# A change to a kernel

A Trainium2 kernel in raw Bass. Each change is traced through the code before it is run; then its result is given, and at the end why.

## The inputs

From the reference program:

~~~python
D_MODEL = 2048
BATCH = 1
SEQ = 256
DEPTH = 2
CHUNK = 64
N_MIXERS = 2
N_ATTN_LAYERS = (DEPTH + 1) // 2
N_SGU_LAYERS = DEPTH // 2
HEAD_DIM = 64
N_HEADS = D_MODEL // HEAD_DIM
N_KV_HEADS = 4
GROUP = N_HEADS // N_KV_HEADS
Q_WIDTH = N_HEADS * HEAD_DIM
KV_WIDTH = N_KV_HEADS * HEAD_DIM
QKV_WIDTH = Q_WIDTH + 2 * KV_WIDTH
WINDOW = 128
WINDOW_CHUNKS = WINDOW // CHUNK
BAND = WINDOW_CHUNKS * CHUNK
ROT_DIM = HEAD_DIM // 4
ROPE_THETA = 500000.0
NEG_INF = -1e30
SGU_BLOCK = 128
SGU_WIDTH = D_MODEL
SGU_GROUPS = 8
SGU_GROUP_DIM = SGU_WIDTH // SGU_GROUPS
D_FF = 4 * D_MODEL
NORM_EPS = 1e-6
POS_OFFSET_MAX = 65536
kernel_name = "hybrid_swa_sink_gmlp_trunk"
_drawn_inputs = setup_inputs
def setup_inputs(seed: int = 0) -> dict:
    key = jax.random.key(seed)
    ks = jax.random.split(key, 16)
    f32 = jnp.float32
    x = jax.random.normal(ks[0], (BATCH, SEQ, D_MODEL), f32)
    offsets = jax.random.randint(ks[1], (BATCH, 1), 0, POS_OFFSET_MAX, dtype=jnp.int32)
    positions = offsets + jnp.arange(SEQ, dtype=jnp.int32)[None, :]
    norm_gains = 1.0 + 0.05 * jax.random.normal(ks[2], (DEPTH, 4, D_MODEL), f32)
    attn_w_qkv = jax.random.normal(ks[3], (N_ATTN_LAYERS, D_MODEL, QKV_WIDTH), f32) * D_MODEL ** -0.5
    attn_w_o = jax.random.normal(ks[4], (N_ATTN_LAYERS, Q_WIDTH, D_MODEL), f32) * Q_WIDTH ** -0.5
    attn_sinks = jax.random.normal(ks[5], (N_ATTN_LAYERS, N_HEADS), f32)
    sgu_w_in = jax.random.normal(ks[6], (N_SGU_LAYERS, D_MODEL, 2 * SGU_WIDTH), f32) * D_MODEL ** -0.5
    sgu_ln_g = 1.0 + 0.05 * jax.random.normal(ks[7], (N_SGU_LAYERS, SGU_WIDTH), f32)
    sgu_ln_b = 0.02 * jax.random.normal(ks[8], (N_SGU_LAYERS, SGU_WIDTH), f32)
    sgu_w_s = jax.random.normal(ks[9], (N_SGU_LAYERS, SGU_GROUPS, SGU_BLOCK, SGU_BLOCK), f32) * SGU_BLOCK ** -0.5
    sgu_b_s = 0.1 * jax.random.normal(ks[10], (N_SGU_LAYERS, SGU_GROUPS, SGU_BLOCK), f32)
    sgu_w_out = jax.random.normal(ks[11], (N_SGU_LAYERS, SGU_WIDTH, D_MODEL), f32) * SGU_WIDTH ** -0.5
    mlp_w_up = jax.random.normal(ks[12], (DEPTH, D_MODEL, D_FF), f32) * D_MODEL ** -0.5
    mlp_w_down = jax.random.normal(ks[13], (DEPTH, D_FF, D_MODEL), f32) * D_FF ** -0.5
    return {"x": x, "positions": positions, "norm_gains": norm_gains,
            "attn_w_qkv": attn_w_qkv, "attn_w_o": attn_w_o, "attn_sinks": attn_sinks,
            "sgu_w_in": sgu_w_in, "sgu_ln_g": sgu_ln_g, "sgu_ln_b": sgu_ln_b,
            "sgu_w_s": sgu_w_s, "sgu_b_s": sgu_b_s, "sgu_w_out": sgu_w_out,
            "mlp_w_up": mlp_w_up, "mlp_w_down": mlp_w_down}
def setup_inputs(seed=0):
    import zlib
    import numpy as np
    out = dict(_drawn_inputs(seed))
    spreads = {}
    factors = {'attn_sinks': 6.809, 'sgu_ln_b': 5.769}
    for name, (base, spread) in spreads.items():
        noise = np.random.default_rng([zlib.crc32(name.encode()), seed]).standard_normal(out[name].shape)
        drawn = base * np.exp(spread * noise) if base else spread * noise
        out[name] = __import__('jax').numpy.asarray(drawn.astype(out[name].dtype))
    for name, factor in factors.items():
        out[name] = (out[name] * factor).astype(out[name].dtype)
    return out
~~~

## The kernel

This version passes the check below. Parts that the changes do not touch are left out, as marked.

~~~python
import math
from contextlib import ExitStack, contextmanager
import numpy as np
import concourse.bass as bass
from concourse import mybir
F32 = mybir.dt.float32
F32R = mybir.dt.float32r
I32 = mybir.dt.int32
ALU = mybir.AluOpType
ACT = mybir.ActivationFunctionType
AX_X = mybir.AxisListType.X
P = 128
SEQ = 256
TOK = SEQ // P
D = 2048
KB = D // P
COL = 512
NB = D // COL
SLAB_KB = 2
# ... lines 20 to 25 left out
HEADS, HD, KVH = 32, 64, 4
GROUP = HEADS // KVH
PAIRED = GROUP // 2
CHUNK = 64
# ... lines 30 to 38 left out
B_KV, B_Q, B_WO = 0, 1, 5
# ... lines 40 to 54 left out
class Chain:
    def __init__(self, eng, sem):
        self.eng, self.sem, self.n = eng, sem, 0
    def link(self, ins):
        self.n = self.n + 1
        ins.then_inc(self.sem, 1)
        self.eng.wait_ge(self.sem, self.n)
    @contextmanager
    def loop(self, start, end, links):
        before = self.n
# ... lines 65 to 68 left out
def trunk(nc, x, positions, gains, w_qkv, w_o, sinks, w_in, ln_g, ln_b, w_s, b_s, w_out, w_up, w_down, out):
    ctx = ExitStack()
    with ctx:
        def sb(name, shape, dt=F32):
            return ctx.enter_context(nc.sbuf_tensor(name, shape, dt))
        def bank(name):
            return ctx.enter_context(nc.psum_tensor(name, [P, COL], F32))
        def sem(name):
            return ctx.enter_context(nc.semaphore(name))
        h = sb("h", [P, TOK, D])
        y = sb("y", [P, TOK, D])
        a_hi = sb("a_hi", [P, KB, SEQ], F32R)
        a_lo = sb("a_lo", [P, KB, SEQ], F32R)
        b_hi = sb("b_hi", [P, KB, SEQ], F32R)
        b_lo = sb("b_lo", [P, KB, SEQ], F32R)
        w_raw = sb("w_raw", [P, RAW_SLOTS, SLAB])
        w_hi = sb("w_hi", [P, SLOTS, SLAB], F32R)
        w_lo = sb("w_lo", [P, SLOTS, SLAB], F32R)
        gain = sb("gain", [P, D])
        s = sb("s", [P, TOK, COL])
        work = sb("work", [P, 3072])
        ident = sb("ident", [P, P])
        gain_rows = sb("gain_rows", [P, P])
        gain_cols = sb("gain_cols", [P, 8 * KB])
        warm = sb("warm", [P, 1])
        bs_rows = sb("bs_rows", [SG, P])
        bs_cols = sb("bs_cols", [P, SG])
        ssq = sb("ssq", [P, TOK, NB])
        pre_ssq = sb("pre_ssq", [P, 2, TOK])
        sum_sq = sb("sum_sq", [P, TOK])
        mean_sq = sb("mean_sq", [P, TOK])
# ... lines 100 to 106 stand in the diff
        turns = sb("turns", [P, 2, TOK, HALF])
# ... lines 108 to 114 stand in the diff
        sink_arg = sb("sink_arg", [P, 2, PAIRED])
        sink_exp = sb("sink_exp", [P, 2, PAIRED])
        p_sum = sb("p_sum", [P, 2, PAIRED])
        den = sb("den", [P, 2, PAIRED])
        r_den = sb("r_den", [P, 2, PAIRED])
        stats = sb("stats", [P, TOK, NB, 6])
        moments = sb("moments", [P, TOK, 2])
        yf = y[:, :, :].rearrange("p t n -> p (t n)")
        k_sb = yf[:, 0:1024].rearrange("p (t n) -> p t n", t=TOK)
        kT = yf[:, 1024:2048].rearrange("p (g n) -> p g n", g=KVH)
        qT = yf[:, 2048:3072].rearrange("p (c h n) -> p c h n", c=4, h=PAIRED)
        k_cur = yf[:, 3072:3072 + SEQ]
        probs = [buf[:, 0:1024].rearrange("p (b n) -> p b n", b=2) for buf in (work, gain)]
        pT = work[:, 1024:2048].rearrange("p (b n) -> p b n", b=2)
        v_band = work[:, 2048:2816].rearrange("p (v n) -> p v n", v=3)
        v_cur = work[:, 2816:3008].rearrange("p (v n) -> p v n", v=3)
        ws_raw = s[:, :, :].rearrange("p t (g n) -> p (t g) n", n=P)
        lnb = work[:, 0:D]
        wsT = work[:, D:D + SG * P].rearrange("p (g n) -> p g n", g=SG)
        acc = [bank("acc0"), bank("acc1")]
        tb = [bank("t0"), bank("t1")]
        scores = ctx.enter_context(nc.psum_tensor("scores", [P, 2, COL], F32))
        sc = [scores[:, 0, :], scores[:, 1, :]]
        ob = [bank("o0"), bank("o1")]
        junk = ob[1]
        x_landed = [sem(f"x_landed{i}") for i in range(UNITS)]
        gains_landed = sem("gains_landed")
        pos_landed = sem("pos_landed")
        sinks_landed = sem("sinks_landed")
        ws_landed = sem("ws_landed")
        row_landed = [sem(f"row_landed{i}") for i in range(6)]
# ... lines 146 to 151 stand in the diff
        half_done = sem("half_done")
        acc_free = sem("acc_free")
        t_filled = sem("t_filled")
        t_hi = sem("t_hi")
        t_lo = sem("t_lo")
        h_ready = sem("h_ready")
        squared = sem("squared")
        y_squared = sem("y_squared")
        y_scaled = sem("y_scaled")
        norm_sum = sem("norm_sum")
        norm_mean = sem("norm_mean")
        norm_root = sem("norm_root")
        norm_done = sem("norm_done")
        small_filled = sem("small_filled")
        small_copied = sem("small_copied")
# ... lines 167 to 193 left out
        def at_least(eng, sem_, value):
            if not isinstance(value, int) or value > 0:
                eng.wait_ge(sem_, value)
# ... lines 197 to 201 left out
        def keys(c):
            return (CHUNK, 0) if c == 0 else (2 * CHUNK, (c - 1) * CHUNK)
# ... lines 204 to 207 left out
        def _(sp):
            def load_x(n):
                pair, t = UNIT[n]
                f = slice(pair * COL, (pair + 1) * COL)
                sp.dma_start(h[:, t, f], x[0].rearrange("(t p) n -> p t n", p=P)[:, t, f]).then_inc(x_landed[n], 16)
            def load_block(blk, w, col, kb0=0, slabs=range(2 * PAIRS)):
                rows = w.rearrange("(k p) n -> p k n", p=P)
                for i in slabs:
                    at_least(sp, lo_made, blk * (2 * PAIRS) + (i + 1 - RAW_SLOTS))
# ... lines 217 to 230 left out
            with sp.Fori(0, NB) as j:
                load_block(j + B_Q, w_qkv[0], j * COL)
# ... lines 233 to 242 left out
            for n in range(UNITS):
                t, c = n // NB, n % NB
                f = slice(c * COL, (c + 1) * COL)
# ... lines 246 to 249 left out
        def _(pool):
            nc.gpsimd.memset(ident[:, :], 0.0).then_inc(consts_made, 1)
            pool.wait_ge(consts_made, 1)
            nc.gpsimd.affine_select(out=ident[:, :], in_=ident[:, :], compare_op=ALU.not_equal, fill=1.0,
# ... lines 254 to 257 left out
            def load_row(n, dst, row):
                pool.dma_start(dst, row.partition_broadcast(P)).then_inc(row_landed[n], 16)
            pool.wait_ge(pt_filled, 2 * KVH)
            load_row(0, gain[:, :], gains[0, 1])
            pool.dma_start(bs_rows[:, :], b_s[0]).then_inc(ws_landed, 16)
            pool.wait_ge(y_scaled, 2 * NB)
            load_row(1, gain[:, :], gains[0, 3])
            load_row(3, lnb, ln_b[0])
            nc.gpsimd.memset(wsT[CHUNK:P, :, 0:CHUNK], 0.0).then_inc(ws_masked, 1)
            pool.wait_ge(y_scaled, 4 * NB)
            pool.wait_ge(h_ready, 2 * UNITS)
            load_row(2, gain[:, :], ln_g[0])
            pool.dma_start(ws_raw, w_s[0].rearrange("g i j -> i g j")).then_inc(ws_landed, 16)
            pool.wait_ge(normed, 2 * NB)
            load_row(4, gain[:, :], gains[1, 1])
            pool.wait_ge(y_scaled, 6 * NB)
# ... lines 274 to 282 stand in the diff
                    kb = i * SLAB_KB + k
# ... lines 284 to 292 stand in the diff
                elif i == 2 * PAIRS - 1:
                    last.then_inc(half_done, 1)
            def multiply(blk, x_hi, x_lo, pair, t, between=None):
                multiply_slab(blk, x_hi, x_lo, 2 * pair, t)
                if between:
                    between()
                multiply_slab(blk, x_hi, x_lo, 2 * pair + 1, t)
            def transpose_s(t, use, ready, count):
                pe.wait_ge(ready, count)
                at_least(pe, t_lo, (use - 1) * 4)
                for k in range(4):
                    last = nc.tensor.transpose(tb[t][:, k * P:(k + 1) * P], s[:, t, k * P:(k + 1) * P], ident[:, :])
                last.then_inc(t_filled, 1)
            def transpose_unit(n, use0, first_layer=False):
                pair, t = UNIT[n]
                if first_layer:
                    pe.wait_ge(x_landed[n], 16)
                else:
                    pe.wait_ge(h_ready, h_base[0] + n + 1)
                at_least(pe, t_lo, (use0 + n - 1) * 4)
                for k in range(4):
                    f = (4 * pair + k) * P
                    last = nc.tensor.transpose(tb[n % 2][:, k * P:(k + 1) * P], h[:, t, f:f + P], ident[:, :])
                last.then_inc(t_filled, 1)
            def last_block(blk, use0=None):
                for pair in (0, 1):
                    for t in range(TOK):
                        multiply(blk, b_hi, b_lo, pair, t)
                for t in range(TOK):
                    for i in range(4, 8):
                        if t == 1 and i == 7 and use0 is not None:
                            transpose_unit(0, use0)
# ... lines 325 to 339 stand in the diff
            h_base = [0]
            def plain_block(blk, x_hi, x_lo, hooks=None, between=None):
                for pair in range(PAIRS):
                    for half in range(TOK):
                        multiply(blk, x_hi, x_lo, pair, half, (between or {}).get((pair, half)))
                        for step in (hooks or {}).get((pair, half), ()):
                            step()
            def transpose_q(g, t):
                pe.wait_ge(rotated, g * TOK + (t + 2))
                for hp in range(PAIRED):
                    last = nc.tensor.transpose(tb[t][:, hp * P:(hp + 1) * P], s[:, t, hp * P:(hp + 1) * P],
                                               ident[:, :])
                last.then_inc(qt_filled, 1)
            def score(g, half):
                if half == 0:
                    pe.wait_ge(qt_copied_act, g + 1)
# ... lines 356 to 359 left out
                for i in range(2):
                    c = 2 * half + i
                    nk, k0 = keys(c)
                    for e in range(2):
                        for a in range(2):
                            row = slice(e * HD, (e + 1) * HD)
# ... lines 366 to 369 left out
            def transpose_p(g, half):
                pe.wait_ge(probs_made, g * 2 + (half + 1))
                for i in (1, 0):
                    nk, _ = keys(2 * half + i)
                    for m in range(PAIRED):
                        last = nc.tensor.transpose(tb[i][0:nk, m * P:(m + 1) * P],
                                                   probs[half][:, i, m * P:m * P + nk], ident[:, :])
                last.then_inc(pt_filled, 1)
            def weigh_v(g, half):
                pe.wait_ge(pt_copied, g * 2 + (half + 1))
                at_least(pe, o_lo, g * 2 + half)
                for i in (1, 0):
                    c = 2 * half + i
                    nk, _ = keys(c)
                    for e in range(2):
                        last = nc.tensor.matmul(ob[i][e * HD:(e + 1) * HD, 0:256], lhsT=v_cur[0:nk, (0, 0, 1, 2)[c], :],
                                                rhs=pT[0:nk, i, e * 256:(e + 1) * 256], start=True, stop=True)
                last.then_inc(o_filled, 1)
            def attend(blk, g, x_hi, x_lo, in_o=False):
# ... lines 389 to 398 left out
                if in_o:
                    steps[2, 1] += [lambda: pe.wait_ge(o_lo, 2 * KVH - 1)]
                    between[3, 0] = lambda: weigh_v(g, 1)
                    steps[3, 0] = [lambda: pe.wait_ge(o_lo, 2 * KVH)]
                plain_block(blk, x_hi, x_lo, steps, between)
            def mlp(base, layer, use0, then):
# ... lines 405 to 409 left out
                def quarter(q, blk, first, then=None, last=False):
                    if first:
                        first_block(blk, use0)
                    else:
                        plain_block(blk, a_hi, a_lo)
                    with pe.Fori(1, NB) as j:
                        plain_block(blk + j, a_hi, a_lo, both(q, j - 1))
                    down(q, blk + NB, 0, both(q, NB - 1))
                    with pe.Fori(1, NB - 1 if last else NB) as j:
                        down(q, blk + (NB + j), j, None)
                    if last:
                        last_block(blk + 2 * NB - 1, then)
                def down(q, blk, j, hooks):
                    for pair in range(PAIRS):
                        if hooks and pair == PAIRS - 1:
                            pe.wait_ge(t_lo, q * (8 * NB) + 4 * (use0 + UNITS + 2 * NB))
                        for half in range(TOK):
                            multiply(blk, b_hi, b_lo, pair, half)
                            for step in (hooks or {}).get((pair, half), ()):
                                step()
                quarter(0, base, True)
# ... lines 431 to 439 stand in the diff
                for g in range(KVH):
                    last = nc.tensor.transpose(tb[t][:, g * P:(g + 1) * P], k_sb[:, t, g * P:(g + 1) * P],
                                               ident[:, :])
                last.then_inc(kt_filled, 1)
            plain_block(B_Q, a_hi, a_lo, {(1, 0): [lambda: transpose_k(0)], (1, 1): [lambda: transpose_k(1)]})
            pe.wait_ge(kt_copied, 2)
            with pe.Fori(0, KVH - 1) as g:
                attend(g + (B_Q + 1), g, a_hi, a_lo)
            pe.wait_ge(o_lo, 2 * (KVH - 1))
            attend(B_WO, KVH - 1, b_hi, b_lo, in_o=True)
            with pe.Fori(1, NB - 1) as j:
                plain_block(j + B_WO, b_hi, b_lo)
            last_block(B_WO + NB - 1, UNITS)
            mlp(B_MLP0, 0, UNITS, T_V)
            first_block(B_V, T_V)
            with pe.Fori(1, NB) as j:
                plain_block(j + B_V, a_hi, a_lo)
            def transpose_ws():
                pe.wait_ge(ws_landed, 32)
                for g in range(SG):
                    last = nc.tensor.transpose(sc[g // 4][:, (g % 4) * P:(g % 4 + 1) * P], ws_raw[:, g, :],
                                               ident[:, :])
                last.then_inc(small_filled, 1)
                nc.tensor.transpose(ob[0][:, 0:SG], bs_rows[:, :], ident[0:SG, 0:SG]).then_inc(small_filled, 1)
            def gate(c):
                for t in range(TOK):
                    pe.wait_ge(normed, 2 * c + t + 1)
                    at_least(pe, gates_ready, 2 * (c - 1) + t + 1)
                    for i in range(2):
                        g = 2 * c + i
                        last = nc.tensor.matmul(sc[t][:, i * SGD:(i + 1) * SGD], lhsT=wsT[:, g, :],
                                                rhs=y[:, t, g * SGD:(g + 1) * SGD], start=True, stop=True)
                    last.then_inc(gates_made, 1)
            def first_gates():
                pe.wait_ge(small_copied, 4)
                pe.wait_ge(ws_masked, 1)
                gate(0)
            plain_block(B_U, a_hi, a_lo, {
# ... lines 478 to 481 left out
            with pe.Fori(1, NB) as j:
                plain_block(j + B_U, a_hi, a_lo, {(0, 0): [lambda: u_to_b(j - 1, 0)],
# ... lines 484 to 486 left out
            plain_block(B_OUT, b_hi, b_lo, {(0, 0): [lambda: u_to_b(NB - 1, 0)],
                                            (0, 1): [lambda: u_to_b(NB - 1, 1)],
                                            (2, 1): [gated_ready]})
            with pe.Fori(1, NB - 1) as j:
                plain_block(j + B_OUT, b_hi, b_lo)
# ... lines 492 to 494 left out
        def _(act):
            def split_slab(blk, i):
                act.wait_ge(slab_landed[i % RAW_SLOTS],
                            blk * (32 * PAIRS // RAW_SLOTS) + 16 * (i // RAW_SLOTS + 1))
                at_least(act, slab_used, blk * (2 * PAIRS) + (i + 1 - SLOTS))
                nc.scalar.activation(w_hi[:, i % SLOTS, :], w_raw[:, i % RAW_SLOTS, :], ACT.Copy).then_inc(hi_made, 1)
# ... lines 501 to 503 left out
            def split_next(blk, *slabs):
                for i in slabs:
                    if not (isinstance(blk, int) and blk == BLOCKS - 1 and i + 2 * LEAD >= 2 * PAIRS):
# ... lines 507 to 509 left out
            def split_unit(n, use0, norm):
                pair, t = UNIT[n]
                act.wait_ge(t_filled, use0 + n + 1)
                for k in range(4):
                    kb = 4 * pair + k
                    last = nc.scalar.activation(a_hi[:, kb, t * P:(t + 1) * P], tb[n % 2][:, k * P:(k + 1) * P],
                                                ACT.Copy, scale=gain_cols[:, norm * KB + kb:norm * KB + kb + 1])
                last.then_inc(t_hi, 1)
            def split_s(t, use, kb0):
                act.wait_ge(t_filled, use + 1)
                nc.scalar.activation(b_hi[:, bass.ds(kb0, 4), t * P:(t + 1) * P],
                                     tb[t][:, :].rearrange("p (k n) -> p k n", k=4), ACT.Copy).then_inc(t_hi, 1)
            def take_root(tok=slice(0, TOK)):
                norms[0] += 1
                act.wait_ge(norm_mean, norms[0])
                nc.scalar.activation(root[:, tok], mean_sq[:, tok], ACT.Sqrt).then_inc(norm_root, 1)
            norms = [0]
            def square_h(t, part):
                f = slice(part * D // 2, (part + 1) * D // 2)
                nc.scalar.activation(b_hi[:, 8 * part + 4 * t:8 * part + 4 * t + 4, :].rearrange("p k n -> p (k n)"),
                                     h[:, t, f], ACT.Square, accum_out=pre_ssq[:, part, t:t + 1]).then_inc(norm_sum, 1)
            def first_block(blk, use0, norm, evac, layer0=False):
                h0 = h_seen[0]
                h_seen[0] += 0 if layer0 else UNITS
                def square(t, part):
                    if layer0:
                        for pair in (2 * part, 2 * part + 1):
                            act.wait_ge(x_landed[UNIT.index((pair, t))], 16)
                    else:
                        act.wait_ge(h_ready, h0 + UNIT.index((2 * part + 1, t)) + 1)
                    square_h(t, part)
                if layer0:
                    split_unit(0, use0, norm)
                    split_slabs(0, 0)
                    split_unit(1, use0, norm)
                    split_slabs(0, 1)
# ... lines 546 to 551 stand in the diff
                if layer0:
                    split_ahead(blk, 0)
                split_unit(4, use0, norm)
                if not layer0:
                    split_next(blk, 0)
                square(0, 0)
                split_unit(5, use0, norm)
                split_next(blk, 2 if layer0 else 1)
                square(1, 0)
                split_unit(6, use0, norm)
                split_next(blk, 3 if layer0 else 2)
                square(0, 1)
                split_unit(7, use0, norm)
                square(1, 1)
                if not layer0:
                    split_next(blk, 3)
# ... lines 568 to 574 left out
            def read_out(blk, t, dst, func):
                product_done(act, blk, t)
                return nc.scalar.activation(dst, acc[t][:, :], func, scale=r_in[:, t:t + 1])
            def square_y(blk, j, t, n):
                act.wait_ge(acc_free, blk * 2 + (t + 1))
                at_least(act, y_squared, j * TOK + (n + t))
# ... lines 581 to 588 left out
            def last_block(blk, n, then=None):
# ... lines 590 to 592 left out
                take_root(slice(0, 1))
# ... lines 594 to 597 left out
                take_root(slice(1, 2))
            def mlp(base, layer, use0, n, then):
                def up_tile(blk, t):
                    read_out(blk, t, s[:, t, :], ACT.Relu).then_inc(acc_free, 1)
                    act.wait_ge(acc_free, blk * 2 + (t + 1))
# ... lines 603 to 623 left out
                    up_splits(q, NB - 1)
                    for pair in range(1, PAIRS):
                        split_ahead(blk + NB, pair)
                    if last:
                        for t in range(TOK):
                            square_y(blk + NB, 0, t, n)
                    if last:
                        with act.Fori(1, NB - 1) as j:
                            product_to_y(blk + NB, j, n)
                        last_block(blk + 2 * NB - 1, n, then)
                    else:
                        with act.Fori(1, NB) as j:
                            product_to_y(blk + NB, j)
                quarter(0, base, True, False)
                with act.Fori(1, QUARTERS - 1) as q:
# ... lines 639 to 662 stand in the diff
            nc.scalar.activation(sincos[:, :, :, :], red[:, :, :, :], ACT.Sin).then_inc(sincos_made, 1)
            def q_evac(blk, t):
                read_out(blk, t, s[:, t, :], ACT.Copy).then_inc(acc_free, 1)
            split_ahead(B_Q, 0)
            split_ahead(B_Q, 1)
            for t in range(TOK):
                act.wait_ge(kt_filled, t + 1)
                nc.scalar.activation(kT[:, :, t * P:(t + 1) * P],
                                     tb[t][:, :].rearrange("p (g n) -> p g n", g=KVH), ACT.Copy
                                     ).then_inc(kt_copied, 1)
            for pair in range(2, PAIRS):
                split_ahead(B_Q, pair)
            for t in range(TOK):
                q_evac(B_Q, t)
            def copy_qT(g):
                act.wait_ge(qt_filled, g * 2 + 1)
                nc.scalar.activation(qT[:, 0:2, :, :].rearrange("p c h n -> p h c n"),
                                     tb[0][:, :].rearrange("p (h c n) -> p h c n", h=PAIRED, c=2), ACT.Copy
                                     ).then_inc(qt_copied_act, 1)
            def exponentials(g, half):
                act.wait_ge(max_made, g * 2 + (half + 1))
                for i in range(2):
                    nk, _ = keys(2 * half + i)
                    for m in range(PAIRED):
                        e, a = m // 2, m % 2
                        nc.scalar.activation(probs[half][:, i, m * P:m * P + nk],
                                             scores[:, e, (2 * i + a) * P:(2 * i + a) * P + nk], ACT.Exp,
                                             bias=neg_max[:, i, m:m + 1], scale=SCALE,
                                             accum_out=p_sum[:, i, m:m + 1])
                nc.scalar.activation(sink_exp[:, :, :], sink_arg[:, :, :], ACT.Exp).then_inc(exp_made, 1)
            def copy_pT(g, half):
                act.wait_ge(pt_filled, g * 2 + (half + 1))
                for i in range(2):
                    nk, _ = keys(2 * half + i)
                    last = nc.scalar.activation(pT[0:nk, i, :], tb[i][0:nk, :], ACT.Copy)
                last.then_inc(pt_copied, 1)
            def split_o(g, half):
                act.wait_ge(o_filled, g * 2 + (half + 1))
                for i in range(2):
                    c = 2 * half + i
                    last = nc.scalar.activation(b_hi[:, bass.ds(g * PAIRED, PAIRED), c * CHUNK:(c + 1) * CHUNK],
                                                ob[i][:, 0:256].rearrange("p (h n) -> p h n", h=PAIRED), ACT.Copy)
# ... lines 705 to 721 left out
            with act.Fori(0, KVH - 1) as g:
                attend(g + (B_Q + 1), g, True)
            attend(B_WO, KVH - 1, False)
            for t in range(TOK):
                square_y(B_WO, 0, t, 0)
            nc.scalar.activation(warm[:, :], ident[:, 0:1], ACT.Sqrt)
# ... lines 728 to 731 left out
            def v_tile(j, t):
                read_out(j + B_V, t, y[:, t, bass.ds(j * COL, COL)], ACT.Gelu_apprx_tanh).then_inc(acc_free, 1)
# ... lines 734 to 741 left out
            def u_evac(j):
                for t in range(TOK):
                    read_out(j + B_U, t, s[:, t, :], ACT.Gelu_apprx_tanh).then_inc(acc_free, 1)
            split_ahead(B_U, 0)
            take_root()
            act.wait_ge(small_filled, 2)
            for i in range(2):
                full = sc[i][:, :].rearrange("p (g n) -> p g n", g=4)
                nc.scalar.activation(wsT[0:CHUNK, 4 * i:4 * i + 4, :], full[0:CHUNK], ACT.Copy)
                nc.scalar.activation(wsT[CHUNK:P, 4 * i:4 * i + 4, CHUNK:P], full[CHUNK:P, :, CHUNK:P],
                                     ACT.Copy).then_inc(small_copied, 1)
            act.wait_ge(small_filled, 3)
            nc.scalar.activation(bs_cols[:, :], ob[0][:, 0:SG], ACT.Copy).then_inc(small_copied, 1)
# ... lines 755 to 771 left out
            nc.scalar.activation(warm[:, :], ident[:, 0:1], ACT.Sqrt)
# ... lines 773 to 777 left out
        def _(dve):
            chain = Chain(dve, dve_chain)
            link = chain.link
# ... lines 781 to 788 left out
            def split_next(blk, *slabs):
                for i in slabs:
                    if not (isinstance(blk, int) and blk == BLOCKS - 1 and i + 2 * LEAD >= 2 * PAIRS):
# ... lines 792 to 794 left out
            def split_unit(n, use0, norm):
                pair, t = UNIT[n]
                dve.wait_ge(t_hi, use0 + n + 1)
                for k in range(4):
                    kb = 4 * pair + k
                    tok = slice(t * P, (t + 1) * P)
                    nc.vector.scalar_tensor_tensor(
                        out=a_lo[:, kb, tok], in0=tb[n % 2][:, k * P:(k + 1) * P],
                        scalar=gain_cols[:, norm * KB + kb:norm * KB + kb + 1],
                        in1=a_hi[:, kb, tok].bitcast(F32), op0=ALU.mult, op1=ALU.subtract).then_inc(t_lo, 1)
            def split_s(t, use, kb0):
                dve.wait_ge(t_hi, use + 1)
                at = (slice(None), bass.ds(kb0, 4), slice(t * P, (t + 1) * P))
                nc.vector.tensor_tensor(b_lo[at], tb[t][:, :].rearrange("p (k n) -> p k n", k=4),
                                        b_hi[at].bitcast(F32), ALU.subtract).then_inc(t_lo, 4)
            def update_h(n, done=h_ready):
                pair, t = UNIT[n]
                f = slice(pair * COL, (pair + 1) * COL)
                last = pair == NB - 1
                nc.vector.scalar_tensor_tensor(out=h[:, t, f], in0=s[:, t, :] if last else y[:, t, f],
                                               scalar=r_out[:, t:t + 1],
                                               in1=h[:, t, f], op0=ALU.mult, op1=ALU.add).then_inc(done, 1)
            def mean(tok=slice(0, TOK)):
                norms[0] += 1
                nc.vector.tensor_scalar(mean_sq[:, tok], sum_sq[:, tok], 1.0 / D, EPS, ALU.mult, ALU.add
                                        ).then_inc(norm_mean, 1)
            def inverse(dst, tok=slice(0, TOK)):
                dve.wait_ge(norm_root, norms[0])
                nc.vector.reciprocal(dst[:, tok], root[:, tok]).then_inc(norm_done, 1)
            def first_block(blk, use0, norm, layer0=False):
# ... lines 825 to 856 left out
                link(nc.vector.tensor_tensor(sum_sq[:, :], pre_ssq[:, 0, :], pre_ssq[:, 1, :], ALU.add))
                mean()
                inverse(r_in)
# ... lines 860 to 863 left out
            def tile_to_y(blk, j, add, t):
                dst = y[:, t, bass.ds(j * COL, COL)]
                product_done(dve, blk, t)
                if add:
                    nc.vector.tensor_tensor(dst, acc[t][:, :], dst, ALU.add).then_inc(acc_free, 1)
                else:
                    nc.vector.tensor_copy(dst, acc[t][:, :]).then_inc(acc_free, 1)
# ... lines 871 to 873 left out
            def scale_y(j, t, n):
                dst = y[:, t, bass.ds(j * COL, COL)]
                dve.wait_ge(y_squared, j * TOK + (n + t + 1))
                nc.vector.tensor_tensor(dst, dst, gain[:, bass.ds(j * COL, COL)], ALU.mult).then_inc(y_scaled, 1)
            def scale_to_s(blk, t):
                dve.wait_ge(acc_free, 2 * blk + t + 1)
                nc.vector.tensor_tensor(s[:, t, :], y[:, t, D - COL:D], gain[:, D - COL:D], ALU.mult
# ... lines 881 to 888 left out
            def finish_y(blk0, add, n, then=None):
# ... lines 890 to 894 left out
                for t in range(TOK):
                    tok = slice(t, t + 1)
# ... lines 897 to 904 left out
                    link(nc.vector.tensor_reduce(sum_sq[:, tok], ssq[:, t, :], AX_X, ALU.add))
                    mean(tok)
                    if t == 1 and then:
                        scale_to_s(blk, t)
                    inverse(r_out, tok)
# ... lines 910 to 915 left out
            def mlp(base, layer, use0, n, then):
# ... lines 917 to 930 left out
                    split_ahead(blk + NB, 0)
                    up_splits(q, NB - 1)
                    for pair in range(1, PAIRS):
                        split_ahead(blk + NB, pair)
                    to_y(blk + NB, 0, not first)
                    if last:
                        for t in range(TOK):
                            scale_y(0, t, n)
                        finish_y(blk + NB, True, n, then)
                    else:
                        with dve.Fori(1, NB) as j:
                            product_to_y(blk + NB, j, not first)
                quarter(0, base, True, False)
                with dve.Fori(1, QUARTERS - 1) as q:
                    quarter(q, q * (2 * NB) + base, False, False)
# ... lines 946 to 954 stand in the diff
                for i in range(2):
                    last = nc.vector.tensor_scalar(turns[:, i], ang[:, :, :], 1.0 / TWO_PI, 0.25 * i, ALU.mult, ALU.add)
                link(last)
                link(nc.vector.tensor_scalar(turns[:, :, :, :], turns[:, :, :, :], ROUNDER, None, ALU.add))
                link(nc.vector.tensor_scalar(turns[:, :, :, :], turns[:, :, :, :], ROUNDER, None, ALU.subtract))
                for n, part in enumerate((PI_1, PI_2, PI_3)):
                    for i in range(2):
                        last = nc.vector.scalar_tensor_tensor(
                            out=red[:, i], in0=turns[:, i], scalar=-part, in1=ang[:, :, :] if n == 0 else red[:, i],
                            op0=ALU.mult, op1=ALU.add)
                    link(last)
# ... lines 966 to 974 stand in the diff
                t1, t2 = x[:, :, :, 0:HALF], x[:, :, :, HALF:ROT]
                n = tiles.stop - tiles.start
                sin, cos = (sincos[:, i, tiles].unsqueeze(2).to_broadcast([P, n, heads, HALF]) for i in range(2))
                part = [rot[:, i, tiles, 0:heads, :] for i in range(4)]
                nc.vector.tensor_tensor(part[0], t1, cos, ALU.mult)
                nc.vector.tensor_tensor(part[1], t2, sin, ALU.mult)
                nc.vector.tensor_tensor(part[2], t2, cos, ALU.mult)
                link(nc.vector.tensor_tensor(part[3], t1, sin, ALU.mult))
                nc.vector.tensor_tensor(t1, part[0], part[1], ALU.subtract)
                nc.vector.tensor_tensor(t2, part[2], part[3], ALU.add).then_inc(rotated, 1)
            dve.wait_ge(sincos_made, 1)
            dve.wait_ge(qkv_evac, 2)
            rotate(k_sb.rearrange("p t (h d) -> p t h d", h=GROUP), slice(0, TOK), GROUP)
            split_ahead(B_Q, 0)
            dve.wait_ge(acc_free, 2 * B_KV + 2)
            nc.vector.tensor_copy(v_band[0:CHUNK, 1, :], v_band[CHUNK:P, 0, :])
            link(nc.vector.tensor_copy(v_band[CHUNK:P, 1, :], v_band[0:CHUNK, 2, :]))
            for pair in range(1, PAIRS):
                split_ahead(B_Q, pair)
            def rotate_q(blk, t):
                dve.wait_ge(acc_free, blk * 2 + (t + 1))
# ... lines 996 to 1001 stand in the diff
            def copy_qT(g):
                dve.wait_ge(qt_filled, g * 2 + 2)
                nc.vector.tensor_copy(qT[:, 2:4, :, :].rearrange("p c h n -> p h c n"),
                                      tb[1][:, :].rearrange("p (h c n) -> p h c n", h=PAIRED, c=2)
                                      ).then_inc(qt_copied_dve, 1)
            def row_max(g, half):
                sink = neg_sink[:, bass.ds(g, 1), :, :].rearrange("p g e a -> p g (e a)").to_broadcast([P, 2, PAIRED])
                dve.wait_ge(scores_made, g * 2 + (half + 1))
                for i in range(2):
                    nk, _ = keys(2 * half + i)
                    rows = scores[:, :, 2 * i * P:(2 * i + 2) * P].rearrange("p e (a n) -> p e a n", a=2)[:, :, :, 0:nk]
                    last = nc.vector.tensor_reduce(mx[:, i, :].rearrange("p (e a) -> p e a", e=2), rows, AX_X, ALU.max)
                link(last)
                link(nc.vector.scalar_tensor_tensor(out=neg_max[:, :, :], in0=mx[:, :, :], scalar=-SCALE,
                                                    in1=sink, op0=ALU.mult, op1=ALU.min))
                nc.vector.tensor_tensor(sink_arg[:, :, :], neg_max[:, :, :], sink, ALU.subtract
                                        ).then_inc(max_made, 1)
            def normalise(g, half):
                dve.wait_ge(exp_made, g * 2 + (half + 1))
                link(nc.vector.tensor_tensor(den[:, :, :], p_sum[:, :, :], sink_exp[:, :, :], ALU.add))
                link(nc.vector.reciprocal(r_den[:, :, :], den[:, :, :]))
                for i in range(2):
                    nk, _ = keys(2 * half + i)
                    p = probs[half][:, i, :].rearrange("p (m n) -> p m n", m=PAIRED)[:, :, 0:nk]
                    last = nc.vector.tensor_tensor(p, p, r_den[:, i, :].unsqueeze(2).to_broadcast([P, PAIRED, nk]),
                                                   ALU.mult)
                last.then_inc(probs_made, 1)
            def split_o(g, half):
                dve.wait_ge(o_hi, g * 2 + (half + 1))
                for i in range(2):
                    c = 2 * half + i
                    at = (slice(None), bass.ds(g * PAIRED, PAIRED), slice(c * CHUNK, (c + 1) * CHUNK))
                    last = nc.vector.tensor_tensor(b_lo[at], ob[i][:, 0:256].rearrange("p (h n) -> p h n", h=PAIRED),
                                                   b_hi[at].bitcast(F32), ALU.subtract)
# ... lines 1036 to 1056 left out
            with chain.loop(0, KVH - 1, LINKS) as g:
                attend(g + (B_Q + 1), g, True)
            attend(B_WO, KVH - 1, False)
# ... lines 1060 to 1066 left out
            def v_stats(j):
                for t in range(TOK):
                    dve.wait_ge(acc_free, j * 2 + (2 * B_V + t + 1))
# ... lines 1070 to 1080 left out
            link(last)
# ... lines 1082 to 1088 left out
            def layer_norm(c):
                f = slice(c * COL, (c + 1) * COL)
                for t in range(TOK):
                    last = nc.vector.scalar_tensor_tensor(out=y[:, t, f], in0=y[:, t, f], scalar=moments[:, t, 0:1],
                                                          in1=gain[:, f], op0=ALU.subtract, op1=ALU.mult)
                link(last)
                for t in range(TOK):
                    nc.vector.scalar_tensor_tensor(out=y[:, t, f], in0=y[:, t, f], scalar=r_out[:, t:t + 1],
                                                   in1=lnb[:, f], op0=ALU.mult, op1=ALU.add).then_inc(normed, 1)
            def gates_to_y(c):
                for t in range(TOK):
                    dve.wait_ge(gates_made, 2 * c + t + 1)
                    for i in range(2):
                        g = 2 * c + i
                        last = nc.vector.tensor_scalar(y[:, t, g * SGD:(g + 1) * SGD], sc[t][:, i * SGD:(i + 1) * SGD],
                                                       bs_cols[:, g:g + 1], None, ALU.add)
                    last.then_inc(gates_ready, 1)
            def apply_gates(j):
                for t in range(TOK):
                    dve.wait_ge(acc_free, j * 2 + (2 * B_U + t + 1))
                    nc.vector.tensor_tensor(s[:, t, :], s[:, t, :], y[:, t, bass.ds(j * COL, COL)], ALU.mult
# ... lines 1110 to 1136 left out
INS = ("x", "positions", "norm_gains", "attn_w_qkv", "attn_w_o", "attn_sinks", "sgu_w_in", "sgu_ln_g", "sgu_ln_b",
# ... lines 1138 to 1151 left out
~~~

## The check

Each version is built for the chip and then run in the instruction-level simulator with its race detector on. The run must end, and the outputs must be finite and agree with the reference within bounds. A version can fail by a data race, a semaphore race, a deadlock, NaN or inf, wrong values, a read of memory that it has not written, or a refusal by the build. The simulator fills memory that was never written with NaN and refuses most reads of bytes that still belong to an earlier tile.

## Change 1, to the kernel above

~~~diff
--- before.py
+++ after.py
@@ -100,7 +100,8 @@
         root = sb("root", [P, TOK])
         r_in = sb("r_in", [P, TOK])
         r_out = sb("r_out", [P, TOK])
-        pos_i = sb("pos_i", [P, TOK], I32)
+        pos_i = sb("pos_i", [TOK, P], I32)
+        pos_rows = sb("pos_rows", [TOK, P])
         pos_f = sb("pos_f", [P, TOK])
         freq = sb("freq", [P, HALF])
         ang = sb("ang", [P, TOK, HALF])
@@ -108,7 +109,7 @@
         red = sb("red", [P, 2, TOK, HALF])
         sincos = sb("sincos", [P, 2, TOK, HALF])
         rot = sb("rot", [P, 4, TOK, GROUP, HALF])
-        sink_rows = sb("sink_rows", [P, KVH * 2, 2])
+        sink_rows = sb("sink_rows", [P, HEADS])
         neg_sink = sb("neg_sink", [P, KVH, 2, 2])
         mx = sb("mx", [P, 2, PAIRED])
         neg_max = sb("neg_max", [P, 2, PAIRED])
@@ -146,6 +147,9 @@
         slab_landed = [sem(f"slab_landed{i}") for i in range(RAW_SLOTS)]
         out_stored = sem("out_stored")
         consts_made = sem("consts_made")
+        zeros_made = sem("zeros_made")
+        pos_cast = sem("pos_cast")
+        pos_filled = sem("pos_filled")
         hi_made = sem("hi_made")
         lo_made = sem("lo_made")
         slab_used = sem("slab_used")
@@ -274,9 +278,9 @@
             load_row(5, gain[:, :], gains[1, 3])
         @block.tensor
         def _(pe):
-            def multiply_slab(blk, x_hi, x_lo, i, t):
-                if i == 0:
-                    at_least(pe, acc_free, blk * 2 + (t - 1))
+            def multiply_slab(blk, x_hi, x_lo, i, t, bank=acc):
+                if i == 0 and not (isinstance(blk, int) and blk <= B_Q):
+                    pe.wait_ge(acc_free, blk * 2 + (t - 1))
                 if t == 0:
                     pe.wait_ge(lo_made, blk * (2 * PAIRS) + (i + 1))
                 for k in range(SLAB_KB):
@@ -284,9 +288,9 @@
                     tok = slice(t * P, (t + 1) * P)
                     col = slice(k * COL, (k + 1) * COL)
                     w1, w2 = w_hi[:, i % SLOTS, col], w_lo[:, i % SLOTS, col]
-                    nc.tensor.matmul(acc[t][:, :], lhsT=x_hi[:, kb, tok], rhs=w1, start=(kb == 0), stop=False)
-                    nc.tensor.matmul(acc[t][:, :], lhsT=x_hi[:, kb, tok], rhs=w2, start=False, stop=False)
-                    last = nc.tensor.matmul(acc[t][:, :], lhsT=x_lo[:, kb, tok], rhs=w1,
+                    nc.tensor.matmul(bank[t][:, :], lhsT=x_hi[:, kb, tok], rhs=w1, start=(kb == 0), stop=False)
+                    nc.tensor.matmul(bank[t][:, :], lhsT=x_hi[:, kb, tok], rhs=w2, start=False, stop=False)
+                    last = nc.tensor.matmul(bank[t][:, :], lhsT=x_lo[:, kb, tok], rhs=w1,
                                             start=False, stop=(kb == KB - 1))
                 if t == 1:
                     last.then_inc(slab_used, 1)
@@ -325,15 +329,23 @@
                         multiply_slab(blk, b_hi, b_lo, i, t)
                 if use0 is not None:
                     transpose_unit(1, use0)
+            def idle_products(count):
+                zeros = b_hi[:, 0:2, :].rearrange("p k n -> p (k n)")
+                for _ in range(count):
+                    nc.tensor.matmul(ob[1][:, :], lhsT=zeros[:, 0:P], rhs=zeros, start=True, stop=True)
             def first_block(blk, use0, first_layer=False):
                 order = [(t, i) for t in range(TOK) for i in range(6)] + [(t, i) for t in range(TOK) for i in (6, 7)]
                 units = {0: 2, 2: 3, 4: 4, 6: 5, 8: 6, 10: 7}
                 if first_layer:
                     transpose_unit(0, use0, True)
+                    pe.wait_ge(pos_cast, 1)
+                    nc.tensor.transpose(ob[0][:, P:P + TOK], pos_rows[:, :], ident[0:TOK, 0:TOK]).then_inc(pos_filled, 1)
+                    idle_products(4)
                     transpose_unit(1, use0, True)
+                    idle_products(5)
                 for step, (t, i) in enumerate(order):
                     pe.wait_ge(t_lo, (use0 + UNIT.index((i // 2, t))) * 4 + (i % 2 + 1) * SLAB_KB)
-                    multiply_slab(blk, a_hi, a_lo, i, t)
+                    multiply_slab(blk, a_hi, a_lo, i, t, sc if first_layer else acc)
                     if step in units:
                         transpose_unit(units[step], use0, first_layer)
                 h_base[0] += 0 if first_layer else UNITS
@@ -431,9 +443,11 @@
                 with pe.Fori(1, QUARTERS - 1) as q:
                     quarter(q, q * (2 * NB) + base, False)
                 quarter(QUARTERS - 1, base + (QUARTERS - 1) * 2 * NB, False, then, True)
+            pe.wait_ge(zeros_made, 1)
+            idle_products(5)
             pe.wait_ge(consts_made, 2)
             pe.wait_ge(gains_landed, 16)
-            nc.tensor.transpose(sc[0][:, 0:P], gain_rows[:, :], ident[:, :]).then_inc(small_filled, 1)
+            nc.tensor.transpose(ob[0][:, 0:P], gain_rows[:, :], ident[:, :]).then_inc(small_filled, 1)
             first_block(B_KV, 0, first_layer=True)
             def transpose_k(t):
                 pe.wait_ge(rotated, 1)
@@ -546,6 +560,7 @@
                 split_unit(2, use0, norm)
                 if layer0:
                     split_slabs(0, 2)
+                    act.dma_start(sink_rows[:, :], sinks[0].partition_broadcast(P)).then_inc(sinks_landed, 16)
                 else:
                     split_ahead(blk - 1, 3)
                 split_unit(3, use0, norm)
@@ -639,24 +654,19 @@
                     quarter(q, q * (2 * NB) + base, False, False)
                 quarter(QUARTERS - 1, base + (QUARTERS - 1) * 2 * NB, False, True)
             act.dma_start(gain_rows[:, :], gains.rearrange("l i (k p) -> (l i k) p", p=P)).then_inc(gains_landed, 16)
+            act.dma_start(pos_i[:, :], positions[0].rearrange("(t p) -> t p", p=P)).then_inc(pos_landed, 16)
             act.wait_ge(consts_made, 2)
             nc.scalar.activation(warm[:, :], ident[:, 0:1], ACT.Sqrt)
-            act.dma_start(pos_i[:, :], positions[0].rearrange("(t p) -> p t", p=P),
-                          allow_slow_non_contiguous=True).then_inc(pos_landed, 16)
-            for i in range(2):
-                act.dma_start(sink_rows[i * CHUNK:(i + 1) * CHUNK, :, :],
-                              sinks[0].rearrange("(a i e) -> i a e", i=2, e=2)[i].partition_broadcast(CHUNK),
-                              allow_slow_non_contiguous=True).then_inc(sinks_landed, 16)
             act.wait_ge(small_filled, 1)
-            nc.scalar.activation(gain_cols[:, :], sc[0][:, 0:P], ACT.Copy).then_inc(small_copied, 1)
+            nc.scalar.activation(gain_cols[:, :], ob[0][:, 0:P], ACT.Copy).then_inc(small_copied, 1)
             act.wait_ge(small_copied, 1)
             def kv_evac(t):
                 product_done(act, B_KV, t)
-                once = acc[t][:, 0:256].rearrange("p (g d) -> p g d", g=KVH)
+                once = sc[t][:, 0:256].rearrange("p (g d) -> p g d", g=KVH)
                 nc.scalar.activation(k_sb[:, t, :].rearrange("p (g e d) -> p g e d", g=KVH, e=2),
                                      once.unsqueeze(2).to_broadcast([P, KVH, 2, HD]), ACT.Copy,
                                      scale=r_in[:, t:t + 1]).then_inc(qkv_evac, 1)
-                nc.scalar.activation(v_band[:, 2 * t, :], acc[t][:, 256:512], ACT.Copy, scale=r_in[:, t:t + 1]
+                nc.scalar.activation(v_band[:, 2 * t, :], sc[t][:, 256:512], ACT.Copy, scale=r_in[:, t:t + 1]
                                      ).then_inc(acc_free, 1)
             first_block(B_KV, 0, 0, kv_evac, layer0=True)
             act.wait_ge(angles_made, 1)
@@ -946,9 +956,9 @@
                 dve.wait_ge(row_landed[1 if layer == 0 else 5], 16)
                 quarter(QUARTERS - 1, base + (QUARTERS - 1) * 2 * NB, False, True)
             def rotary_angles():
-                dve.wait_ge(pos_landed, 16)
+                dve.wait_ge(pos_filled, 1)
                 dve.wait_ge(consts_made, 2 + HALF)
-                link(nc.vector.tensor_copy(pos_f[:, :], pos_i[:, :]))
+                link(nc.vector.tensor_copy(pos_f[:, :], ob[0][:, P:P + TOK]))
                 for t in range(TOK):
                     last = nc.vector.tensor_scalar(ang[:, t, :], freq[:, :], pos_f[:, t:t + 1], None, ALU.mult)
                 link(last)
@@ -966,9 +976,9 @@
                 link(nc.vector.tensor_scalar(red[:, 1], red[:, 1], math.pi / 2, None, ALU.add))
                 nc.vector.tensor_scalar(red[:, :, :, :], red[:, :, :, :], PI_MAX, -PI_MAX, ALU.min, ALU.max
                                         ).then_inc(angles_made, 1)
-                dve.wait_ge(sinks_landed, 32)
-                link(nc.vector.tensor_scalar(neg_sink[:, :, :, :], sink_rows[:, :, :].rearrange("p (g a) e -> p g e a", a=2),
-                                             -1.0, None, ALU.mult))
+            nc.vector.memset(b_hi[:, 0:2, :].bitcast(F32), 0.0).then_inc(zeros_made, 1)
+            dve.wait_ge(pos_landed, 16)
+            nc.vector.tensor_copy(pos_rows[:, :], pos_i[:, :]).then_inc(pos_cast, 1)
             dve.wait_ge(small_copied, 1)
             first_block(B_KV, 0, 0, layer0=True)
             def rotate(x, tiles, heads):
@@ -996,6 +1006,13 @@
                 rotate(s[:, t:t + 1, :].rearrange("p t (h d) -> p t h d", h=GROUP), slice(t, t + 1), GROUP)
             rotate_q(B_Q, 0)
             rotate_q(B_Q, 1)
+            dve.wait_ge(sinks_landed, 16)
+            for i in range(2):
+                half = slice(i * CHUNK, (i + 1) * CHUNK)
+                last = nc.vector.tensor_scalar(
+                    neg_sink[half, :, :, :],
+                    sink_rows[half, :].rearrange("p (g a i e) -> p i g e a", g=KVH, a=2, i=2)[:, i], -1.0, None, ALU.mult)
+            link(last)
             def copy_cur(g):
                 nc.vector.tensor_copy(k_cur, kT[:, bass.ds(g, 1), :].rearrange("p g n -> p (g n)"))
                 nc.vector.tensor_copy(v_cur, v_band[:, :, bass.ds(g * HD, HD)]).then_inc(cur_copied, 1)
~~~

### Trace

1. Hunks in order.
 - Buffers: `pos_i` becomes `[TOK, P]` I32, `pos_rows` `[TOK, P]` is new, and `sink_rows` becomes `[P, HEADS]`.
 - Semaphores: `zeros_made`, `pos_cast` and `pos_filled` are new.
 - `multiply_slab` gets `bank=acc`, and the `acc_free` wait is dropped for integer `blk <= B_Q`.
 - `idle_products` writes `ob[1]` from `b_hi[:, 0:2, :]`. The first layer adds a position transpose into `ob[0][:, P:P+TOK]` and puts block 0 in `sc`.
 - The PE start waits for `zeros_made`, and the gain transpose moves from `sc[0]` to `ob[0][:, 0:P]`.
 - ACT: the sink DMA moves into `first_block`, the position DMA is by rows, the gain copy reads `ob[0]`, and `kv_evac` reads `sc`.
 - DVE: `rotary_angles` reads `ob[0]`, the sink negation moves after `rotate_q`, and a memset of `b_hi` and a cast to `pos_rows` are added.

2. Dropped `acc_free` waits. For block 0 the old values were -1 (t=0) and 0 (t=1), so there was no wait. For block 1 they were 1 and 2, guarding block 0's banks. Block 0 now writes `sc`, so block 1 is the first writer of `acc[0]` and `acc[1]`. Block 2 waits for 3 and 4, and loop-valued blocks are not integers and keep the wait. `kv_evac` still adds 2 to `acc_free`, so later counts hold.

3. Could `score` overwrite `sc` before `kv_evac` has read it? DVE waits `qkv_evac` 2 and `acc_free` 2 before the `v_band` copies. `rotate_q` then waits `acc_free` 3 and 4 before its rotations, and PE's `transpose_q` waits `rotated`, with t+2 at g=0. `score` follows through `qt_copied_act`. Both the K and V reads precede it.

4. `zeros` operand: `b_hi[:, 0:2, :]` is 2 x 256 = 512 columns, `lhsT` is 128 of them, and the output is 512 fp32, one bank. The memset covers exactly those bytes as fp32. DVE issues it first, with `zeros_made` 1, and PE waits for 1. A zero has the same bits in both types. The Trainium skill does not say whether an fp32 writer may feed a float32r product, so a small build risk stays.

5. Who overwrites those zeros? `square_h(0, 0)` writes `b_hi[:, 0:4]` on ACT. It follows `split_unit(4)`, which waits `t_filled` 5. PE makes that increment with unit 4, at step 4 of the order loop, after all 5 + 4 + 5 idle products. The Trainium skill (tensor engine page) states that matmuls complete in program order, so the reads are finished.

6. `ob[1]` under idle products: nothing reads the result. The first later use is `weigh_v` or the `junk` alias, both reached only after attention work that depends on PE's later increments.

7. Positions: the row view puts tokens t*128+p at `pos_i[t, p]`. DVE waits `pos_landed` 16 and casts to fp32, at most 65535 + 255, exact. PE waits `pos_cast` 1 and transposes [2,128] with `ident[0:2, 0:2]` into [128,2]. DVE reads after `pos_filled` 1. Layout, dtype and first writers agree, and `consts_made` 2 was awaited earlier on PE.

8. Bank sharing in `ob[0]`. First access: PE `nc.tensor.transpose(ob[0][:, 0:P], gain_rows...)`, giving `small_filled` 1. Second: ACT `wait_ge(small_filled, 1)`, then a read of `ob[0][:, 0:P]` on all partitions, giving `small_copied` 1. Third: PE write of `ob[0][:, P:P + TOK]`, columns 128 to 129, on all partitions. Does anything put the third after the second?

9. PE's waits between the first and third are `x_landed[0]` 16 inside `transpose_unit(0)`, where `at_least(t_lo, -4)` is void, and then `pos_cast` 1. `x_landed[0]` comes from an SP DMA. `pos_cast` comes from DVE, whose preceding waits are `pos_landed` 16 alone; its `dve.wait_ge(small_copied, 1)` stands one line after the cast. `pos_landed` comes from a DMA that ACT issues before the gain read. PE never waits `small_copied` or a `t_hi` or `t_lo` count before this transpose.

10. So if x and the positions land early, ACT can be at its gain read (or still waiting on its Sqrt warm-up) while PE writes columns 128 to 129 of the same 2 KiB bank in the same quadrants. The Trainium skill's PSUM page says a PE write against an ACT access in one bank and quadrant collides even at disjoint columns, and asks for a guard by bank. Before the change, the gain transpose stood in `sc[0]` with no second PE write there until far later. This conflict is new and unclosed.

11. DVE's read of `ob[0]`: it sits in `rotary_angles`, defined after and run no earlier than the `small_copied` wait if called from `first_block`; the call line is left out. With that placement it follows ACT's read.

12. Sinks: the old view was head = 4a + 2i + e over a = 0..7. The new `(g a i e)` splits that a into g and a, so head = 8g + 4a + 2i + e, the same values. Partitions 0-63 take i=0 and 64-127 take i=1, as before. One DMA gives 16 and the wait is 16. One `link` was removed and one added, so the chain count before the loop is unchanged.

13. Deadlock test: DVE's memset and cast need only the position DMA, which ACT issues without waiting. PE then passes `zeros_made` and `pos_cast`, and ACT gets `small_filled`. No cycle appears.

14. Weighing: the arithmetic and counts hold. The one open fault is the `ob[0]` pair of steps 8 to 10, which no wait orders. Bytes are disjoint, so only a check by bank sees it. The forecast is a PSUM bank conflict reported as a data race, with the float32r memset a lesser risk of refusal.

Verdict before the run: it fails with a data race (chance of passing: 27 in 100).

### Result

The version failed with a data race.

~~~text
PsumBankConflict: PSUM bank conflict (core 0): PE WRITE(o0) and the earlier Activation READ(o0) both use PSUM bank 6, partitions 0-31, and nothing orders them: the earlier instruction is Activation instruction #4 and engine PE is only synchronized with Activation instructions through #0.
Prior Instruction I-6779 : ACT Activation wait:S[small_filled]>=1 out=[dt.float32@gain_cols_set:[[128, 128], [1, 128]]] in=[dt.float32@o0_set:[[512, 128], [1, 128]], 0, 1, 0] func=ActivationFunctionType.Copy  update:S[small_copied]++1
Current Instruction I-1229 :  PE Matmult wait:S[pos_cast]>=1 out=[dt.float32@o0_set+128:[[512, 128], [1, 2]]] in=[dt.float32@ident_set:[[128, 2], [1, 2]], dt.float32@pos_rows_set:[[128, 2], [1, 128]]] start_tensor_calc=True stop_tensor_calc=True is_transpose=True tile_size=(32, 128) tile_position=(0, 0)  update:S[pos_filled]++1
~~~

## Trying a fix

Steps 8 to 10 found it: bank 6 is `ob[0]`, I-6779 is the gain copy and I-1229 the position transpose, which waits only `pos_cast`. PE must also wait for `small_copied` 1, which the gain copy already raises.

~~~diff
--- before.py
+++ after.py
@@ -339,4 +339,5 @@
                 if first_layer:
                     transpose_unit(0, use0, True)
+                    pe.wait_ge(small_copied, 1)
                     pe.wait_ge(pos_cast, 1)
                     nc.tensor.transpose(ob[0][:, P:P + TOK], pos_rows[:, :], ident[0:TOK, 0:TOK]).then_inc(pos_filled, 1)
~~~

The gain copy adds the first count of `small_copied`, so PE now writes columns 128 to 129 only after that read. The copy needs just `consts_made` and `small_filled` 1, both available before the new wait, so no cycle forms. Later increments come from the same ACT queue after the counted one. DVE's read follows through `pos_filled`. The remaining risk is a second fault behind this one, in the `sc` banks, the sinks or a left-out line. Chance of passing: 85 in 100.

The patched version passed the check.

The run confirms that the `small_copied` wait orders the `ob[0]` pair; the patched version was not run on a chip. This cures the fault. The patch gives up overlap: the position transpose and `idle_products(4)` now follow ACT's gain copy.

## Why change 1 failed

The deciding rule, in both the message and the PSUM page that step 10 cites, is that accesses of two engines must be ordered by bank and 32-partition quadrant, not by column. Before the change, the gain result stood alone in `sc[0]`, and positions reached DVE by DMA without PE. On a chip, an overlap in time would raise `PSUM_COLLISION` and could corrupt ACT's gain read, by the PSUM page (not run).

The trace in hindsight. The forecast was right, and steps 8 to 10 decided it: they name the two accesses, list PE's waits and show that none implies ACT's read. Step 4's doubt about the fp32 memset feeding a float32r product is settled for this check only: the build accepted it, and the patched version keeps the memset and the idle products. Step 11 rested on the left-out call of `rotary_angles` and said so. It is wrong there that `rotary_angles` is defined after the `small_copied` wait: the definition stands before it, and only the place of the call matters. Step 6 rested, without saying so, on left-out uses of `junk`. The passing run shows that the checker finds no fault in the `b_hi`, `sc`, sink and dropped `acc_free` changes of steps 2, 3, 5 and 12, taken together; no run tested them one by one.

To carry over. When a change lets two engines access one PSUM bank in a shared 32-partition quadrant, look for a wait that implies the earlier access has completed before the later one starts, even if the columns are disjoint.
